# A change to a kernel

A Trainium2 kernel in raw Bass for eight cores. Each change is traced through the code before it is run; then its result is given, and at the end why.

## The inputs

From the reference program:

~~~python
D_MODEL = 1024
BATCH = 1
SEQ = 1024
DEPTH = 1
CHUNK = 64
N_MEM = 256
RMS_EPS = 1e-6
NEG_INF = -1e30
D_FF = 2816
ML_HEADS = 4
ML_DV = D_MODEL // 8
ML_DQK = ML_DV // 2
ML_V_W = ML_HEADS * ML_DV
ML_QK_W = ML_HEADS * ML_DQK
CONV_W = 4
SW_QHEADS = 8
SW_KVHEADS = 2
SW_DH = 64
SW_Q_W = SW_QHEADS * SW_DH
SW_KV_W = SW_KVHEADS * SW_DH
WINDOW = 128
WIN_CHUNKS = WINDOW // CHUNK
ROPE_THETA = 500000.0
ROT_DIM = SW_DH // 4
MX_HEADS = 4
MX_DH = 128
MX_W = MX_HEADS * MX_DH
N_BRANCH = 3
IN_SIZES = (ML_QK_W, ML_QK_W, ML_V_W, ML_HEADS, ML_HEADS, ML_V_W,
            SW_Q_W, SW_KV_W, SW_KV_W, MX_W, N_BRANCH * D_MODEL)
IN_TOTAL = int(sum(IN_SIZES))
IN_SPLITS = [int(s) for s in np.cumsum(IN_SIZES)[:-1]]
kernel_name = "hybrid_mlstm_swa_memattn_macaron"
~~~

The reference program's inputs, by name, type and shape, before any split over the cores:

~~~text
x: float32 [1, 1024, 1024]
mem: float32 [1, 256, 1024]
positions: int32 [1, 1024]
ffn1_norm: float32 [1, 1024]
ffn1_w_in: float32 [1, 1024, 5632]
ffn1_w_out: float32 [1, 2816, 1024]
mix_norm: float32 [1, 1024]
mem_norm: float32 [1, 1024]
w_in: float32 [1, 1024, 5896]
b_gate: float32 [1, 3072]
ml_conv_q: float32 [1, 4, 256]
ml_conv_k: float32 [1, 4, 256]
ml_b_i: float32 [1, 4]
ml_b_f: float32 [1, 4]
ml_out_norm: float32 [1, 512]
sw_q_norm: float32 [1, 64]
sw_k_norm: float32 [1, 64]
sw_sinks: float32 [1, 8]
mx_w_kv: float32 [1, 1024, 1024]
mx_q_norm: float32 [1, 128]
mx_k_norm: float32 [1, 128]
w_br_ml: float32 [1, 512, 1024]
w_br_sw: float32 [1, 512, 1024]
w_br_mx: float32 [1, 512, 1024]
w_out: float32 [1, 1024, 1024]
ffn2_norm: float32 [1, 1024]
ffn2_w_in: float32 [1, 1024, 5632]
ffn2_w_out: float32 [1, 2816, 1024]
~~~

## The kernel

This version passes the check below. Parts that the changes do not touch are left out, as marked.

~~~python
import math
from contextlib import ExitStack
import numpy as np
import concourse.bass as bass
from concourse import mybir
F32 = mybir.dt.float32
F32R = mybir.dt.float32r
I32 = mybir.dt.int32
ALU = mybir.AluOpType
ACT = mybir.ActivationFunctionType
AX = mybir.AxisListType
CORES = 8
P = 128
D = 1024
KD = D // P
T = 1024
HT = T // 2
# ... lines 18 to 26 left out
WIN = 192
# ... lines 28 to 32 left out
NGATE = 6
# ... lines 34 to 43 left out
B_V = B_MEM + 8
B_CQ = B_V + 4
# ... lines 46 to 49 left out
B_MO = B_MQ + 2
B_GATE = B_MO + 4
B_BR = B_GATE + 4 * NGATE
B_OUT = B_BR + 12
B_FFN2 = B_OUT + 8
NB = B_FFN2 + 6 * FG
RAWS, RAWS_OWN, RAWS2 = 4, 8, 17
UNITS_HELD = 4
SPLITS, SPLITS2 = 4, 3
# ... lines 59 to 73 left out
PI_IN = 3.1415925
def win_block(g):
    return B_FFN2 + 4 * g + 2 * max(g - 2, 0)
# ... lines 77 to 92 stand in the diff
def split_index(n):
    i = SPLIT_AT[n]
    if n < B_FFN2:
# ... lines 96 to 102 stand in the diff
FACTOR = {P1: A11, P2: A12, P4: A22}
FIRST_ORDER = (P1, P2, P5, P6, P3, P7, P4)
ORDER = (P1, P5, P6, P7, P2, P3, P4)
# ... lines 106 to 127 left out
UNIT = {_u: _j for _j, _u in enumerate(UNITS)}
# ... lines 129 to 137 left out
OUT_BANK = {P1: 4, P5: 0, P2: 4, P4: 0, P7: 4, P6: 0, P3: 4}
# ... lines 139 to 197 left out
def build(nc, xT, xrows, memT, pos, ceil_d, neg_d, wts, cols_d, const_d, sel_d, bg_d, out):
    with ExitStack() as top:
        def sem(name):
            return top.enter_context(nc.semaphore(name))
        def era(side):
            st = ExitStack()
            def sb(name, shape, dt=F32):
                return st.enter_context(nc.sbuf_tensor(name, shape, dt, side=side))
            return st, sb
# ... lines 207 to 210 left out
        base, sb = era("left")
# ... lines 212 to 214 left out
        over, sb_over = era("left")
# ... lines 216 to 229 left out
        e0, sb = era("left")
        over, sb_over = era("left")
        hs_free = sb_over("hs_free", [P, 7, 4, HT])
        over.close()
        hs_hi = sb("hs_hi", [P, 7, 4, HT], F32R)
        over, sb_over = era("left")
        hs_sums = sb_over("hs_sums", [P, 7, 4, HT])
        over.close()
        hs_lo = sb("hs_lo", [P, 7, 4, HT], F32R)
        e0.close()
        e3, sb = era("left")
        third, fourth = ([sb(f"{n}_{part}", [P, 1024], F32R)[:, :] for part in ("hi", "lo")] for n in ("third", "fourth"))
        whi, wlo = ([x[:, 2 * i:2 * i + 2, :].rearrange("p a b -> p (a b)") for i in range(2)] + [third[o], fourth[o]]
                    for o, x in enumerate((unit_his, unit_los)))
# ... lines 244 to 250 left out
        em_, sb = era("left")
        mh_hi = sb("mh_hi", [P, KD, NMEM], F32R)
        mh_lo = sb("mh_lo", [P, KD, NMEM], F32R)
# ... lines 254 to 261 stand in the diff
        es_, sb = era("left")
        sq = sb("sq", [P, 4, HT])
        acc = sb("acc", [P, 2, HT])
        mem_sqs = sb("mem_sqs", [P, KD * NMEM])
        mem_rs = sb("mem_rs", [P, NMEM])
        es_.close()
        eh.close()
        eo, sb = era("left")
        o_hi = sb("o_hi", [P, KD, P], F32R)
        o_lo = sb("o_lo", [P, KD, P], F32R)
        sel_r = sb("sel_r", [NGATE, NGATE * P], F32R)[:, :]
        bg_hi, bg_lo = (sb(n, [NGATE, HT], F32R)[:, :] for n in ("bg_hi", "bg_lo"))
        raw += [sb(f"raw{RAWS + i}", [P, 1024]) for i in range(RAWS_OWN)]
        right, sb = era("right")
        to_line(sb, "right_edge", LINE - TOP % LINE)
        e1, sb = era("right")
        x1 = sb("x1", [P, KD, T])
        e2m, sb = era("right")
        memx = sb("memx", [P, KD, NMEM])
        e2m.close()
        e2f, sb = era("right")
        sa = sb("sa", [P, 2, HT])
        uf = sb("uf", [P, 2, 2, HT])
        e2u, sb = era("right")
        over, sb_over = era("right")
        us_free = sb_over("us_free", [P, 7, HT])
        over.close()
        us_hi = sb("us_hi", [P, 7, HT], F32R)
        over, sb_over = era("right")
# ... lines 291 to 296 left out
        e2u.close()
        e2f.close()
        e1.close()
        ex, sb = era("right")
        x_tok = sb("x_tok", [P, D])
        m0, sb = era("right")
# ... lines 303 to 312 left out
        r1, sb = era("right")
# ... lines 314 to 318 left out
        r1.close()
        r2, sb = era("right")
        sel = sb("sel", [NGATE, 8 * P])
        bg = sb("bg", [NGATE, HT])
        negrow = sb("negrow", [1, 2 * P])
# ... lines 324 to 330 stand in the diff
        v_win = sb("v_win", [P, 2, P])
        p_mx = sb("p_mx", [P, MXH, NMEM])
        pt_mx = sb("pt_mx", [P, 2 * MXH, P])
        p_sw = sb("p_sw", [P, SWH, P])
# ... lines 335 to 341 stand in the diff
        m_sw, nb_sw, sum_sw, ri_sw, es_in, es = (sb(n, [P, SWH]) for n in ("m_sw", "nb_sw", "sum_sw", "ri_sw", "es_in", "es"))
        r2.close()
# ... lines 344 to 351 stand in the diff
        f_sa = sb("f_sa", [P, 2, FW])
        f_u = sb("f_u", [P, 2, FW])
        whi += [sb(f"whi{SPLITS + i}", [P, 1024], F32R)[:, :] for i in range(SPLITS2)]
        wlo += [sb(f"wlo{SPLITS + i}", [P, 1024], F32R)[:, :] for i in range(SPLITS2)]
# ... lines 356 to 359 left out
        e2, sb = era("right")
        raw += [sb(f"raw{RAWS + i}", [P, 1024]) for i in range(RAWS_OWN, RAWS2)]
        e2.close()
        ex.close()
        right.close()
        ez.close()
        eo.close()
        el.close()
        e3.close()
        base.close()
        def flat(ap):
            return ap.rearrange("p a b -> p (a b)")
# ... lines 372 to 376 left out
        ktok_flat = flat(ktok[:, :, :])
# ... lines 378 to 381 left out
        h_own_parts = [(slice(0, 5), p_mxf[:, 0:5 * WIN].rearrange("p (k n) -> p k n", k=5)),
# ... lines 383 to 402 left out
        bank = [pair[i // 2][:, (i % 2) * HT:(i % 2 + 1) * HT] for i in range(8)]
        raw_loaded = [sem(f"raw_loaded{i}") for i in range(RAWS + RAWS2)]
        hi_by = {e: sem(f"hi_by_{e}") for e in ("pool", "act")}
        lo_by = {e: sem(f"lo_by_{e}") for e in ("pool", "dve")}
        block_done = sem("block_done")
        unit_sum, unit_hi, unit_ready, unit_done, copied, summed = (
            sem(n) for n in ("unit_sum", "unit_hi", "unit_ready", "unit_done", "products_copied", "products_summed"))
        ssq_ready, rms1_ready, rs1_ready, rows_ready = (sem(n) for n in ("ssq_ready", "rms1_ready", "rs1_ready", "rows_ready"))
        hs_filled, hs_kept, hs_used, hs_last, hs_rounded, hs_ready = (
            sem(n) for n in ("hs_filled", "hs_kept", "hs_used", "hs_last", "hs_rounded", "hs_ready"))
        const_in, cols_in, own_in = (
            sem(n) for n in ("const_in", "cols_in", "own_in"))
        x_in = [sem(f"x_in{i}") for i in range(NT)]
        out_done = sem("out_done")
        mem_sq, mem_sum, mem_rms, mem_h, mem_hi, mem_ready = (
            sem(n) for n in ("mem_sq", "mem_sum", "mem_rms", "mem_h", "mem_hi", "mem_ready"))
        h_hi_ready, h_ready, sq_ready, sq_used, sum_ready, rms_ready, rs_ready = (
            sem(n) for n in ("h_hi_ready", "h_ready", "sq_ready", "sq_used", "sum_ready", "rms_ready", "rs_ready"))
        a_silu, uf_ready, u_hi_ready, u_ready, o_full, x_added = (
            sem(n) for n in ("a_silu", "uf_ready", "u_hi_ready", "u_ready", "o_full", "x_added"))
        xt_turned, xt_copied, k_copied = (
            sem(n) for n in ("xt_turned", "xt_copied", "k_copied"))
        z_ready, z_soft, w_arg, rws_arg, rows_exp, cw_turned, cwt_ready = (
            sem(n) for n in ("z_ready", "z_soft", "w_arg", "rws_arg", "rows_exp", "cw_turned", "cwt_ready"))
        own_scaled, own_hi = sem("own_scaled"), sem("own_hi")
        conv_done, k_silu, r1_done = (sem(n) for n in ("conv_done", "k_silu", "r1_done"))
        c_squared, c_sum, c_rms, ck_ready, cv_ready = (
            sem(n) for n in ("c_squared", "c_sum", "c_rms", "ck_ready", "cv_ready"))
        v_full, v_used, kt_turned, kt_copied, state_done, cst_ready = (
            sem(n) for n in ("v_full", "v_used", "kt_turned", "kt_copied", "state_done", "cst_ready"))
        cq_squared, sk_squared, sq_scaled, sq_squared, sv_copied = (
            sem(n) for n in ("cq_squared", "sk_squared", "sq_scaled", "sq_squared", "sv_copied"))
        k_sum, k_rms, k_norm, k_swap, k_ready, stats_done, rq_rms = (
            sem(n) for n in ("k_sum", "k_rms", "k_norm", "k_swap", "k_ready", "stats_done", "rq_rms"))
        sin_arg, rope_ready, q_swap, q_ready = (sem(n) for n in ("sin_arg", "rope_ready", "q_swap", "q_ready"))
# ... lines 438 to 458 stand in the diff
            sem(n) for n in ("f_silu", "f_prod", "f_turned", "f_ut_hi", "f_ut", "f_out", "y_ready"))
        dve_own, act_own = sem("dve_own"), sem("act_own")
        block = top.enter_context(nc.Block())
        def half(t):
            return slice(t * HT, (t + 1) * HT)
        def loaded(n):
            return raw_loaded[raw_slot(n)], 16 * LOADS[n]
        def raw_of(n):
            return raw[raw_slot(n)]
        def split_signal(n):
            return lo_by[lo_engine(n)], LO_COUNT[n]
        def split_slot(n):
            s = split_index(n)[0]
            return whi[s], wlo[s]
        def split_hi(eng, n):
            before = split_index(n)[1]
            if before is not None:
                eng.wait_ge(block_done, before + 1)
            else:
                eng.wait_ge(unit_done, IN_DONE + 2 * max(SPLIT_AT[n] - 1, 0))
            eng.wait_ge(*loaded(n))
            w, r = split_slot(n)[0][:, :], raw_of(n)[:, :]
            if hi_engine(n) == "act":
                eng.activation(w, r, ACT.Copy).then_inc(hi_by["act"], 1)
            else:
                eng.tensor_scalar(w, r, 1.0, 0.0, ALU.mult, ALU.add).then_inc(hi_by["pool"], 1)
        def split_lo(eng, n):
# ... lines 486 to 488 left out
            if n != B_K:
                eng.tensor_tensor(lo[:, :], raw_of(n)[:, :], hi[:, :], ALU.subtract).then_inc(done, 1)
            else:
                wide_hi, wide_raw = (w.rearrange("p (k n) -> p k n", k=KD) for w in (hi[:, :], raw_of(n)[:, :]))
                eng.tensor_tensor(wide_hi[:, :, 64:100], wide_raw[:, :, 0:36], wide_hi[:, :, 0:36], ALU.subtract).then_inc(done, 1)
        def act_splits(act, first, end):
            for n in range(first, end):
                if is_split(n) and hi_engine(n) == "act":
                    split_hi(act, n)
        def dve_splits(dve, first, end):
            for n in range(first, end):
                if is_split(n) and lo_engine(n) == "dve":
                    split_lo(dve, n)
# ... lines 502 to 558 left out
        def round_unit(eng, j):
# ... lines 560 to 567 left out
            eng.activation(unit_slot(j)[0], unit_whole(j), ACT.Copy).then_inc(unit_hi, 1)
        def rest_unit(eng, j):
            eng.wait_ge(unit_hi, j + 1)
            eng.tensor_tensor(unit_slot(j)[1], unit_whole(j), unit_slot(j)[0], ALU.subtract).then_inc(unit_ready, 1)
# ... lines 572 to 601 left out
        def split_x(eng, o):
            k, t = BY_HALF[o]
            eng.wait_ge(h_hi_ready, o + 1)
            eng.scalar_tensor_tensor(h_lo[:, k, half(t)], x1[:, k, half(t)], col("mix", k), h_hi[:, k, half(t)],
                                     ALU.mult, ALU.subtract).then_inc(h_ready, 1)
        @block.sync
        def _(sp):
            def load_first(m):
                if m >= RAWS:
                    sp.wait_ge(*first_split(m - RAWS))
                sp.dma_start(raw[m % RAWS][:, :], wts[m]).then_inc(raw_loaded[m % RAWS], 16)
            def load(n):
                if n >= B_FFN2 + RAWS + RAWS2:
# ... lines 615 to 624 stand in the diff
                    sp.wait_ge(h_own_ready, 1)
                elif n >= RAWS:
                    m = n - RAWS
                    sp.wait_ge(*(split_signal(m) if is_split(m) else (block_done, m + 1)))
                else:
                    sp.wait_ge(*first_split(FIRST + n - RAWS))
                sp.dma_start(raw_of(n)[:, :], wts[FIRST + n]).then_inc(raw_loaded[raw_slot(n)], 16)
            def load_rows(j):
                sp.dma_start(x_rows[:, j, :], xrows[j]).then_inc(x_in[j], 16)
            sp.dma_start(cols[:, :], cols_d).then_inc(cols_in, 16)
# ... lines 635 to 642 left out
            sp.wait_ge(hs_filled, len(FILLS))
            for k in range(KD):
                sp.dma_start(x1[:, k, :], xT[:, k, :]).then_inc(x_in[k], 16)
            for m in range(RAWS, FIRST):
                load_first(m)
            sp.wait_ge(unit_done, UNIT["in", NF - 1, P5] + 1)
            sp.dma_start(cst[:, :], const_d).then_inc(const_in, 16)
            for n in range(RAWS):
                load(n)
            sp.wait_ge(u_ready, len(U_READY))
            sp.dma_start(memx[:, :, :], memT).then_inc(cols_in, 16)
            for n in LOAD_ORDER[RAWS:]:
                load(n)
            for i in range(2):
                sp.wait_ge(y_ready, i + 1)
                sp.dma_start(out[:, half(i)], y_out[:, half(i)]).then_inc(out_done, 16)
            sp.wait_ge(out_done, 32)
        @block.gpsimd
        def _(pool):
# ... lines 662 to 667 left out
            def last_operand(k):
                pool.wait_ge(hs_ready, k + 1)
                first, second = hs_sums[:, P4, k, :], hs_sums[:, P6, k, :]
                pool.tensor_tensor(first, first, second, ALU.subtract).then_inc(hs_last, 1)
# ... lines 672 to 707 left out
        def _(pe):
            def passes(dst, w_hi, w_lo, m_hi, m_lo, first, last):
                pe.matmul(dst, w_hi, m_hi, start=first, stop=False)
                pe.matmul(dst, w_hi, m_lo, start=False, stop=False)
                return pe.matmul(dst, w_lo, m_hi, start=False, stop=last)
# ... lines 713 to 715 left out
            def row_weight(n, c):
                hi, lo = split_slot(n)
                return hi[:, half(c)], lo[:, half(c)]
# ... lines 719 to 742 left out
            def part_of_product(tile, i, k):
                hi, lo = unit_slot(UNIT["in", tile, i])
                w = slice(k * P, (k + 1) * P)
                dst = bank[product_bank(tile, i)]
# ... lines 747 to 796 left out
            def product_out(p, i):
# ... lines 798 to 801 left out
                for d in range(4):
# ... lines 803 to 811 left out
                    dst = bank[OUT_BANK[i] + d]
# ... lines 813 to 922 left out
            for b in range(4):
# ... lines 924 to 939 left out
                for late in {0: (), 1: (0, 1)}.get(b, (b,)):
                    for c in range(2):
                        mm = values(late, c, NT - 1)
                    mm.then_inc(block_done, 1)
            def own_group(into, first, n, first_token, tokens):
                pe.wait_ge(*loaded(n))
                pe.wait_ge(v_used, V_BANK.index(into) + 1)
                dst = bank[into][:, first:first + tokens]
# ... lines 948 to 950 left out
                mm.then_inc(block_done, 1)
# ... lines 952 to 957 left out
            pe.wait_ge(h_own_ready, 1)
# ... lines 959 to 969 left out
            pe.wait_ge(*loaded(n))
# ... lines 971 to 974 left out
            mm.then_inc(block_done, 1)
# ... lines 976 to 986 left out
            pe.matmul(bank[1][:, 256:256 + WIN], blk64, k_sq, start=True, stop=True).then_inc(k_sum, 1)
# ... lines 988 to 997 left out
            pe.matmul(bank[6][:, 256:256 + WIN], perm, k_win[:, :], start=True, stop=True).then_inc(k_swap, 1)
            def gate_group(g):
                dst = bank[g % 2]
# ... lines 1001 to 1005 left out
                    pe.wait_ge(own_scaled, 3)
                for part in (bg_hi, bg_lo):
# ... lines 1008 to 1020 stand in the diff
            pe.wait_ge(*mo_done)
            pe.wait_ge(ck_ready, 1)
# ... lines 1023 to 1027 left out
            pe.matmul(bank[3], perm, flat(q_sw[:, :, :]), start=True, stop=True).then_inc(q_swap, 1)
            gate_group(1)
            def turn_mx(first, end):
                pe.wait_ge(*mx_prob)
# ... lines 1032 to 1053 left out
            pe.wait_ge(*sw_prob)
# ... lines 1055 to 1057 left out
            pe.wait_ge(*mx_pt)
# ... lines 1059 to 1068 left out
            pe.wait_ge(*mq_ready)
# ... lines 1070 to 1074 left out
            pe.wait_ge(*sw_pt)
# ... lines 1076 to 1088 left out
            pe.wait_ge(*sc_ready)
            pe.wait_ge(*qd_ready)
            pe.wait_ge(*y_c_done)
# ... lines 1092 to 1094 left out
            pe.wait_ge(*y_b_done)
# ... lines 1096 to 1098 left out
                               start=False, stop=h == 3, skip_group_check=True)
            mm.then_inc(ml_by_pe, 1)
            gate_group(5)
# ... lines 1102 to 1108 stand in the diff
                for t in range(2):
# ... lines 1110 to 1119 stand in the diff
                if t == 0:
                    pe.wait_ge(*t_arg)
                for k in range(4):
                    mm = pe.transpose(bank[6 + t][:, k * P:(k + 1) * P], mg[:, t, k * P:(k + 1) * P], ident)
                mm.then_inc(mt_turned, 1)
            def turn_x2(t):
                pe.wait_ge(x2_ready, t + 1)
                for k in range(4):
                    mm = pe.transpose(bank[6 + t][:, k * P:(k + 1) * P], x_tok[:, (4 * t + k) * P:(4 * t + k + 1) * P], ident)
                mm.then_inc(h2_turned, 1)
# ... lines 1130 to 1141 stand in the diff
            def project(q):
                for c in range(2):
                    n = wout_block(q) + c
                    pe.wait_ge(*split_signal(n))
                    if c == 0:
                        pe.wait_ge(f_ut, q + 1)
                    for t in range(2):
                        mm = passes(bank[6 + t], ut_hi[:, q % 2, c, :], ut_lo[:, q % 2, c, :], *row_weight(n, t),
# ... lines 1150 to 1152 left out
                    mm.then_inc(block_done, 1)
# ... lines 1154 to 1160 left out
            for g in range(FG):
                if g >= 4:
                    pe.wait_ge(f_prod, g - 3)
                for b in range(4):
                    n = win_block(g) + b
                    pe.wait_ge(*split_signal(n))
# ... lines 1167 to 1171 left out
                    mm.then_inc(block_done, 1)
# ... lines 1173 to 1184 left out
        def _(act):
# ... lines 1186 to 1197 left out
            def keep_fill(f):
# ... lines 1199 to 1201 left out
                if col == 0:
                    act.activation(hs_hi[:, (P1, P2)[k // 4], k % 4, :], b, ACT.Copy, scale=gain).then_inc(hs_kept, 1)
                elif k < 4:
                    act.activation(hs_sums[:, P7, k, :], b, ACT.Copy, scale=gain).then_inc(hs_kept, 1)
# ... lines 1206 to 1373 left out
            act.wait_ge(block_done, B_V + 4)
            act.wait_ge(h_own_ready, 1)
            for k, own in h_own_parts:
                act.activation(o_hi[:, k, :], own[:, :, WIN - P:WIN], ACT.Copy).then_inc(own_hi, 1)
            act.wait_ge(own_in, 64)
            act.activation(sel_r, sel[:, 0:NGATE * P], ACT.Copy).then_inc(own_hi, 1)
            act.activation(bg_hi, bg[:, :], ACT.Copy).then_inc(own_hi, 1)
            act.wait_ge(block_done, B_CQ + 4)
# ... lines 1382 to 1384 left out
            act.activation(ktok_flat[:, 0:8 * P], wide[3], ACT.Copy).then_inc(kt_copied, 1)
            act.wait_ge(block_done, B_SK + 1)
            act.activation(k_win[:, :], bank[1][:, 0:WIN], ACT.Copy)
            act.activation(k_sq, bank[1][:, 0:WIN], ACT.Square).then_inc(sk_squared, 1)
            act.wait_ge(kt_turned, 2)
            act.activation(ktok_flat[:, 8 * P:2 * NPRE * P], wide[3][:, 0:(2 * NPRE - 8) * P], ACT.Copy).then_inc(kt_copied, 1)
            act.wait_ge(sq_scaled, 1)
            act.activation(sq_sq, bank[2], ACT.Square).then_inc(sq_squared, 1)
            act.wait_ge(block_done, B_SV + 1)
            act.activation(flat(v_win[:, :, :]), bank[3][:, 0:2 * P], ACT.Copy).then_inc(sv_copied, 1)
# ... lines 1395 to 1398 left out
            act.activation(k_rstd, bank[1][:, 256:256 + WIN], ACT.Sqrt, bias=col("eps"), scale=1.0 / 64).then_inc(k_rms, 1)
            act.wait_ge(mq_conv, 2)
            act.activation(ml_q[:, :, :], q_acc, ACT.Silu).then_inc(ml_by_act, 1)
            act_splits(act, *G(0, 0, 2))
            act.wait_ge(block_done, B_MO + 4)
            act.activation(flat(y_a[:, :, :]), bank[5], ACT.Sigmoid).then_inc(ml_by_act, 1)
            act_splits(act, *G(0, 2, 4))
            def gate(g):
                act.wait_ge(block_done, B_GATE + 4 * g + 4)
                act.activation(gates[:, g, :], bank[g % 2], ACT.Sigmoid).then_inc(gate_done, 1)
            act_splits(act, *G(1, 0, 3))
            gate(0)
            act.wait_ge(*mx_bias)
# ... lines 1412 to 1414 left out
            ins.then_inc(mx_by_act, 1)
            act_splits(act, *G(1, 3, 4))
            act_splits(act, *G(2, 0, 3))
            gate(1)
            act.wait_ge(*mx_turned)
            act.activation(pt_mxf, wide[2], ACT.Copy).then_inc(mx_by_act, 1)
            act.wait_ge(*sw_bias)
# ... lines 1422 to 1426 left out
            ins.then_inc(sw_by_act, 1)
            act_splits(act, *G(2, 3, 4))
            act_splits(act, *G(3, 0, 3))
            gate(2)
# ... lines 1431 to 1442 stand in the diff
            act.activation(ml_e, ml_e, ACT.Exp).then_inc(ml_by_act, 1)
            act_splits(act, *G(4, 3, 4))
            act_splits(act, *G(5, 0, 3))
            gate(4)
            act.wait_ge(*numden)
            chain(act.activation(num_sb, bank[2], ACT.Copy))
# ... lines 1449 to 1464 stand in the diff
            act.wait_ge(ms2_ready, 3)
            act.activation(norm_s[:, 0:1], norm_s[:, 1:2], ACT.Sqrt, bias=col("eps"), scale=1.0 / D).then_inc(rms2_ready, 1)
            def copy_u(q):
                act.wait_ge(f_turned, q + 1)
                if q >= 2:
                    act.wait_ge(block_done, wout_block(q - 2) + 2)
                act.activation(flat(ut_hi[:, q % 2, :, :]), bank[4 + q % 2][:, 0:FW], ACT.Copy).then_inc(f_ut_hi, 1)
            for g in range(FG):
                n = win_block(g)
                act_splits(act, *splits_of(g))
                act.wait_ge(block_done, n + 4)
# ... lines 1476 to 1482 left out
            act_splits(act, NB - 2, NB)
            copy_u(FG - 1)
        @block.vector
        def _(dve):
# ... lines 1487 to 1491 left out
            def turn_x():
                for q in (Q_T1, Q_T2):
                    for d in range(4):
# ... lines 1495 to 1497 left out
                        dve.tensor_tensor(part, one, two, ALU.subtract).then_inc(x_added, 1)
            def turn_back():
                for q in (Q_T1, Q_T2):
                    for d in range(4):
                        whole, part = quadrant(Q_E, d), quadrant(q, d)
                        dve.wait_ge(x_added, X_OUT)
                        dve.tensor_tensor(part, whole, part, ALU.subtract if q == Q_T1 else ALU.add).then_inc(x_added, 1)
# ... lines 1505 to 1693 left out
            dve.wait_ge(block_done, B_K + 1)
# ... lines 1695 to 1701 left out
            dve.sem_inc(z_ready, 1)
            chain(dve.scalar_tensor_tensor(irow[:, :], irow[:, :], col("bi", 0, 0, 4), mrow[:, :], ALU.add, ALU.add))
            def copy_k(f):
                for t in range(2):
                    dve.wait_ge(block_done, B_K + f + 2)
# ... lines 1707 to 1726 left out
            chain(dve.tensor_tensor(rws[:, 0, :], lrow[:, OWN:T], mrow[:, OWN:T], ALU.subtract))
# ... lines 1728 to 1742 left out
            chain(dve.tensor_copy(flat(cwt[:, :, :]), bank[4][:, 0:NT * MLH]))
# ... lines 1744 to 1746 left out
            for k, own in h_own_parts:
                ins = dve.tensor_tensor(own, h_hi[:, k, T - WIN:T], h_lo[:, k, T - WIN:T], ALU.add)
            chain(ins)
            last = rs2[:, 1, HT - WIN:HT].unsqueeze(1)
# ... lines 1751 to 1757 stand in the diff
            chain(dve.scalar_tensor_tensor(gains[:, 1:2], col("mxq"), float(P) ** -0.5, col("mxk"), ALU.mult, ALU.mult))
            dve.wait_ge(c_rms, 1)
            chain(dve.reciprocal(c_rstd, c_rstd))
            dve.wait_ge(c_squared, 1)
            dve.scalar_tensor_tensor(flat(ck[:, :, :]), flat(ck[:, :, :]), gains[:, 1:2], c_rstd, ALU.mult, ALU.mult).then_inc(ck_ready, 1)
# ... lines 1763 to 1765 left out
            for table, turn in ((rope_s, 0.0), (rope_c, 0.25)):
                chain(dve.tensor_scalar(turns, angle, 1.0 / (2 * math.pi), turn, ALU.mult, ALU.add))
                chain(dve.tensor_scalar(turns, turns, ROUND, ROUND, ALU.add, ALU.subtract))
# ... lines 1769 to 1780 left out
            for t in range(NT):
# ... lines 1782 to 1787 left out
                else:
                    dve.wait_ge(block_done, B_V + 4)
                    dve.tensor_scalar(flat(vs[:, :, :]), bank[V_BANK[t]], rst[:, t:t + 1], None, ALU.mult).then_inc(v_used, 1)
            for k, own in h_own_parts:
                dve.wait_ge(own_hi, 1 if k.start == 0 else 2)
                dve.tensor_tensor(o_lo[:, k, :], own[:, :, WIN - P:WIN], o_hi[:, k, :], ALU.subtract).then_inc(own_scaled, 1)
            dve.wait_ge(own_hi, 4)
            dve.tensor_tensor(bg_lo, bg[:, :], bg_hi, ALU.subtract).then_inc(own_scaled, 1)
            dve.wait_ge(block_done, B_SQ + 4)
            dve.tensor_scalar(flat(q_sw[:, :, :]), bank[2], gains[:, 0:1], None, ALU.mult).then_inc(sq_scaled, 1)
            dve.wait_ge(block_done, B_MQ + 2)
# ... lines 1799 to 1814 left out
            dve.wait_ge(*mq_silu)
            dve.tensor_scalar(ml_q[:, :, :], ml_q[:, :, :], 64 ** -0.5, None, ALU.mult).then_inc(ml_by_dve, 1)
# ... lines 1817 to 1831 left out
            dve.wait_ge(*mo_done)
# ... lines 1833 to 1836 left out
            dve.scalar_tensor_tensor(nb_mx[:, :], m_mx[:, :], -1.0, rq[:, 0:4], ALU.mult, ALU.mult).then_inc(mx_by_dve, 1)
            dve.wait_ge(q_swap, 1)
            own_s, own_c = (t[:, WIN - P:WIN].unsqueeze(1).broadcast_to([P, 4, P]) for t in (rope_s, rope_c))
# ... lines 1840 to 1843 left out
            dve_splits(dve, *G(1, 2, 4))
            dve.wait_ge(*mx_exp)
            chain(dve.reciprocal(ri_mx[:, :], sum_mx[:, :]))
            dve.tensor_tensor(p_mx[:, :, :], p_mx[:, :, :], ri_mx[:, :].unsqueeze(2).broadcast_to([P, MXH, NMEM]), ALU.mult
                              ).then_inc(mx_by_dve, 1)
            dve_splits(dve, *G(2, 0, 3))
# ... lines 1850 to 1856 left out
            dve.tensor_tensor(es_in[:, :], sink, m_sw[:, :], ALU.subtract).then_inc(sw_by_dve, 1)
            dve_splits(dve, *G(2, 3, 4))
            dve.wait_ge(*sw_exp)
            chain(dve.tensor_tensor(sum_sw[:, :], sum_sw[:, :], es[:, :], ALU.add))
            chain(dve.reciprocal(ri_sw[:, :], sum_sw[:, :]))
            dve.tensor_tensor(p_sw[:, :, :], p_sw[:, :, :], ri_sw[:, :].unsqueeze(2).broadcast_to([P, SWH, P]), ALU.mult
                              ).then_inc(sw_by_dve, 1)
            dve_splits(dve, *G(3, 0, 3))
            dve.wait_ge(*kq_done)
# ... lines 1866 to 1871 stand in the diff
                ins = dve.tensor_scalar(ml_e[:, h * P:(h + 1) * P], bank[6][:, h * P:(h + 1) * P], cwt[:, NT - 1, h:h + 1], 0.0, ALU.add, ALU.min)
            ins.then_inc(ml_by_dve, 1)
# ... lines 1874 to 1893 stand in the diff
            for t in range(2):
                dve.wait_ge(block_done, B_BR + 4 + 2 * t + 2)
                gated_product(mg[:, t, :], 4 + t, bank[4 + t])
# ... lines 1897 to 1908 stand in the diff
                dve.tensor_tensor(h2_f[:, 4 * t:4 * t + 4, :], by_tile(bank[6 + t]),
                                  gain[:, 4 * t:4 * t + 4].unsqueeze(2).broadcast_to([P, 4, P]), ALU.mult).then_inc(h2_gain, 1)
                dve.wait_ge(h2_hi_ready, t + 1)
                dve.tensor_tensor(h2_lo[:, 4 * t:4 * t + 4, :], h2_f[:, 4 * t:4 * t + 4, :], h2_hi[:, 4 * t:4 * t + 4, :], ALU.subtract
# ... lines 1913 to 1918 left out
            def split_ut(q):
                dve.wait_ge(f_ut_hi, q + 1)
                dve.tensor_tensor(flat(ut_lo[:, q % 2, :, :]), bank[4 + q % 2][:, 0:FW], flat(ut_hi[:, q % 2, :, :]), ALU.subtract).then_inc(f_ut, 1)
            for g in range(FG):
                dve_splits(dve, *splits_of(g))
# ... lines 1924 to 1930 left out
            dve_splits(dve, NB - 2, NB)
            split_ut(FG - 1)
            for t in range(2):
                if t == 0:
                    dve.wait_ge(f_out, 1)
                else:
                    dve.wait_ge(block_done, NB)
                dve.scalar_tensor_tensor(y_out[:, half(t)], bank[6 + t], 0.5, x_tok[:, half(t)], ALU.mult, ALU.add).then_inc(y_ready, 1)
# ... lines 1939 to 2057 left out
~~~

## The check

Each version is built for the chip and then run in the instruction-level simulator with its race detector on. The run must end, and the outputs must be finite and agree with the reference within bounds. A version can fail by a data race, a semaphore race, a deadlock, NaN or inf, wrong values, a read of memory that it has not written, or a refusal by the build. The simulator fills memory that was never written with NaN and refuses most reads of bytes that still belong to an earlier tile.

## Change 1, to the kernel above

~~~diff
--- before.py
+++ after.py
@@ -77,16 +77,14 @@
 def wout_block(q):
     return B_FFN2 + 4 * min(q + 3, FG) + 2 * q
 def is_split(n):
-    if n < B_CQ:
-        return True
-    if B_GATE <= n < B_BR:
-        return (n - B_GATE) % 4 < 3
-    return n >= B_FFN2
+    return n < B_CQ or n >= B_GATE
 SPLIT_BLOCKS = [_b for _b in range(NB) if is_split(_b)]
 SPLIT_AT = {_b: _i for _i, _b in enumerate(SPLIT_BLOCKS)}
 def hi_engine(n):
     return "pool" if n < B_MEM + 4 else "act"
 def lo_engine(n):
+    if B_BR <= n < B_FFN2:
+        return ("dve", "pool")[(n - B_BR) % 2]
     return "pool" if n < B_CQ or n < B_FFN2 and SPLIT_AT[n] % 3 == 2 else "dve"
 def raw_slot(n):
     return (FIRST + n) % RAWS if n < B_FFN2 else (RAWS + n - B_FFN2) % (RAWS + RAWS2)
@@ -96,7 +94,10 @@
         return SPLITS - 1 - i % SPLITS, SPLIT_BLOCKS[i - SPLITS] if i >= SPLITS else None
     i -= SPLIT_AT[B_FFN2]
     slots = SPLITS + SPLITS2
-    return (SPLITS + i) % slots, n - slots if i >= slots else B_BR - 1
+    s = (SPLITS + i) % slots
+    if i >= slots:
+        return s, n - slots
+    return s, B_BR - 1 if s >= SPLITS else max(m for m in SPLIT_BLOCKS[:SPLIT_AT[B_FFN2]] if split_index(m)[0] == s)
 A_ROWS, B_ROWS = 0, 1
 A11, A12, A21, A22 = ((which, k) for which in (A_ROWS, B_ROWS) for k in range(2))
 P1, P2, P5, P6, P7, P3, P4 = range(7)
@@ -254,8 +255,8 @@
         em_.close()
         el, sb = era("left")
         gates = sb("gates", [P, NGATE, HT])
-        y_c = sb("y_c", [P, 4, P])
-        y_b = sb("y_b", [P, 4, P])
+        y_c = sb("y_c_lo", [P, 4, P], F32R)
+        y_b = sb("y_b_lo", [P, 4, P], F32R)
         eh, sb = era("left")
         h_hi = sb("h_hi", [P, KD, T], F32R)
         h_lo = sb("h_lo", [P, KD, T], F32R)
@@ -324,7 +325,6 @@
         q_mx = sb("q_mx", [P, 4, P])
         q_sw = sb("q_sw", [P, 4, P])
         q_rot = sb("q_rot", [P, 4, P])
-        h_67 = sb("h_67", [P, 2, P])
         k_win = sb("k_win", [P, WIN])
         rope_c = sb("rope_c", [P, WIN])
         rope_s = sb("rope_s", [P, WIN])
@@ -335,7 +335,10 @@
         pt_sw = sb("pt_sw", [P, SWH, P])
         ml_q = sb("ml_q", [P, 2, P])
         ks = sb("ks", [P, MLH, P])
-        y_a = sb("y_a", [P, 4, P])
+        over, sb_over = era("right")
+        y_a = sb_over("y_a", [P, 4, P])
+        over.close()
+        y_a_lo = sb("y_a_lo", [P, 4, P], F32R)
         gains = sb("gains", [P, 2])
         rq = sb("rq", [P, 12])
         m_mx, nb_mx, sum_mx, ri_mx = (sb(n, [P, MXH]) for n in ("m_mx", "nb_mx", "sum_mx", "ri_mx"))
@@ -344,8 +347,14 @@
         m0.close()
         ez, sb = era("left")
         mg = sb("mg", [P, 2, HT])
-        mtmp = sb("mtmp", [P, 2, HT])
-        mt = sb("mt", [P, KD, P])
+        over, sb_over = era("left")
+        mtmp = sb_over("mtmp", [P, 2, HT])
+        over.close()
+        mt_lo = sb("mt_lo", [P, KD, P], F32R)
+        mt_hi = sb("mt_hi", [P, KD, P], F32R)
+        over, sb_over = era("left")
+        y_hi = sb_over("y_hi", [P, 3, 4, P], F32R)
+        over.close()
         h2_f = sb("h2_f", [P, KD, P])
         h2_hi = sb("h2_hi", [P, KD, P], F32R)
         h2_lo = sb("h2_lo", [P, KD, P], F32R)
@@ -438,21 +447,21 @@
         mx_by_pe, mx_by_act, mx_by_dve = sem("mx_by_pe"), sem("mx_by_act"), sem("mx_by_dve")
         sw_by_pe, sw_by_act, sw_by_dve = sem("sw_by_pe"), sem("sw_by_act"), sem("sw_by_dve")
         mx_scores, mx_turned, mx_out = ((mx_by_pe, i) for i in (1, 2, 3))
-        mx_exp, mx_pt, y_c_done = ((mx_by_act, i) for i in (1, 2, 3))
-        mx_bias, mx_prob = ((mx_by_dve, i) for i in (1, 2))
+        mx_exp, mx_pt, y_c_hi = ((mx_by_act, i) for i in (1, 2, 3))
+        mx_bias, mx_prob, y_c_done = ((mx_by_dve, i) for i in (1, 2, 3))
         sw_scores, sw_turned, sw_out = ((sw_by_pe, i) for i in (1, 2, 3))
-        sw_exp, sw_pt, y_b_done = ((sw_by_act, i) for i in (1, 2, 3))
-        sw_bias, sw_prob = ((sw_by_dve, i) for i in (1, 2))
+        sw_exp, sw_pt, y_b_hi = ((sw_by_act, i) for i in (1, 2, 3))
+        sw_bias, sw_prob, y_b_done = ((sw_by_dve, i) for i in (1, 2, 3))
         gate_done = sem("gate_done")
         mq_conv, ks_ready = sem("mq_conv"), sem("ks_ready")
         ml_by_pe = sem("ml_by_pe")
         ml_by_act = sem("ml_by_act")
         ml_by_dve = sem("ml_by_dve")
         kq_done, b_rows, numden, ms_done = ((ml_by_pe, i) for i in range(1, 5))
-        mq_silu, mo_done, em_copied, e_exp, den_abs, d2_ready, t_root = ((ml_by_act, i) for i in range(1, 8))
-        mq_ready, qd_ready, e_arg, sc_ready, dn_ready, t_arg, y_a_done = ((ml_by_dve, i) for i in range(1, 8))
-        gated, mt_turned, mt_ready, x2_ready, h_own_ready = (
-            sem(n) for n in ("gated", "mt_turned", "mt_ready", "x2_ready", "h_own_ready"))
+        mq_silu, mo_done, em_copied, e_exp, den_abs, d2_ready, t_root, y_a_hi = ((ml_by_act, i) for i in range(1, 9))
+        mq_ready, qd_ready, e_arg, sc_ready, dn_ready, t_arg, y_a_made, y_a_done = ((ml_by_dve, i) for i in range(1, 9))
+        gated, mt_turned, mt_rounded, mt_ready, x2_ready, h_own_ready = (
+            sem(n) for n in ("gated", "mt_turned", "mt_rounded", "mt_ready", "x2_ready", "h_own_ready"))
         ms2_ready, rms2_ready, ffn2_rs_ready, h2_turned, h2_gain, h2_hi_ready, h2_ready = (
             sem(n) for n in ("ms2_ready", "rms2_ready", "ffn2_rs_ready", "h2_turned", "h2_gain", "h2_hi_ready", "h2_ready"))
         f_silu, f_prod, f_turned, f_ut_hi, f_ut, f_out, y_ready = (
@@ -615,10 +624,10 @@
                     m = n - RAWS - RAWS2
                     sp.wait_ge(*(split_signal(m) if is_split(m) else (block_done, m + 1)))
                 elif n >= B_FFN2 + RAWS2:
-                    sp.wait_ge(block_done, B_FFN2)
+                    sp.wait_ge(*split_signal(max(m for m in range(B_OUT, B_FFN2) if raw_slot(m) == raw_slot(n))))
                 elif n >= B_FFN2 + RAWS_OWN:
                     for signal in (((kt_turned, 2), (ks_ready, 1)), ((kt_turned, 2), (ks_ready, 1)), (mx_scores,), (mx_out,),
-                                   (y_a_done,))[min(n - B_FFN2 - RAWS_OWN, 4)]:
+                                   (y_a_made,))[min(n - B_FFN2 - RAWS_OWN, 4)]:
                         sp.wait_ge(*signal)
                 elif n >= B_FFN2:
                     sp.wait_ge(block_done, B_V + 4)
@@ -1008,13 +1017,10 @@
                     pe.matmul(dst, sel_r[:, g * P:(g + 1) * P], part, start=part is bg_hi, stop=False)
                 for b in range(4):
                     n = B_GATE + 4 * g + b
-                    pe.wait_ge(*(split_signal(n) if is_split(n) else loaded(n)))
+                    pe.wait_ge(*split_signal(n))
                     for c in range(2):
                         k = 2 * b + c
-                        if is_split(n):
-                            mm = passes(dst, o_hi[:, k, :], o_lo[:, k, :], *row_weight(n, c), False, False)
-                        else:
-                            mm = pe.matmul(dst, h_67[:, c, :], raw_of(n)[:, half(c)], start=False, stop=c == 1)
+                        mm = passes(dst, o_hi[:, k, :], o_lo[:, k, :], *row_weight(n, c), False, k == KD - 1)
                     mm.then_inc(block_done, 1)
             gate_group(0)
             pe.wait_ge(mq_conv, 2)
@@ -1102,7 +1108,7 @@
             pe.wait_ge(*den_abs)
             pe.wait_ge(*em_copied)
             pe.matmul(bank[6], ones, sqn, start=True, stop=True).then_inc(ml_by_pe, 1)
-            for i, (y, y_done) in enumerate(((y_c, y_c_done), (y_b, y_b_done), (y_a, y_a_done))):
+            for i, (y, y_done) in enumerate(((y_c, y_c_done), (y_b, y_b_done), (y_a_lo, y_a_done))):
                 pe.wait_ge(*y_done)
                 if i == 1:
                     pe.wait_ge(gate_done, NGATE)
@@ -1110,10 +1116,10 @@
                     dst = bank[(4, 0, 2)[i] + t]
                     for p in range(2):
                         n = B_BR + 4 * i + 2 * t + p
-                        pe.wait_ge(*loaded(n))
+                        pe.wait_ge(*split_signal(n))
                         for c in range(2):
                             k = 2 * p + c
-                            mm = pe.matmul(dst, y[:, k, :], raw_of(n)[:, half(c)], start=k == 0, stop=k == 3)
+                            mm = passes(dst, y_hi[:, i, k, :], y[:, k, :], *row_weight(n, c), k == 0, k == 3)
                         mm.then_inc(block_done, 1)
             for t in range(2):
                 pe.wait_ge(gated, t + 1)
@@ -1130,12 +1136,12 @@
             for t in range(2):
                 for p in range(4):
                     n = B_OUT + 4 * t + p
-                    pe.wait_ge(*loaded(n))
+                    pe.wait_ge(*split_signal(n))
                     for c in range(2):
                         k = 2 * p + c
                         if t == 0 and k % 4 == 0:
                             pe.wait_ge(mt_ready, k // 4 + 1)
-                        mm = pe.matmul(bank[t], mt[:, k, :], raw_of(n)[:, half(c)], start=k == 0, stop=k == KD - 1)
+                        mm = passes(bank[t], mt_hi[:, k, :], mt_lo[:, k, :], *row_weight(n, c), k == 0, k == KD - 1)
                     mm.then_inc(block_done, 1)
                     if t == 1 and p == 1:
                         turn_x2(0)
@@ -1431,12 +1437,12 @@
             act.wait_ge(*sw_turned)
             act.activation(flat(pt_sw[:, :, :]), wide[3], ACT.Copy).then_inc(sw_by_act, 1)
             act.wait_ge(*mx_out)
-            act.activation(flat(y_c[:, :, :]), bank[2], ACT.Copy).then_inc(mx_by_act, 1)
+            act.activation(flat(y_hi[:, 0, :, :]), bank[2], ACT.Copy).then_inc(mx_by_act, 1)
             act_splits(act, *G(3, 3, 4))
             act_splits(act, *G(4, 0, 3))
             gate(3)
             act.wait_ge(*sw_out)
-            act.activation(flat(y_b[:, :, :]), bank[3], ACT.Copy).then_inc(sw_by_act, 1)
+            act.activation(flat(y_hi[:, 1, :, :]), bank[3], ACT.Copy).then_inc(sw_by_act, 1)
             act.wait_ge(*b_rows)
             act.activation(em_sb, bank[7], ACT.Copy).then_inc(ml_by_act, 1)
             act.wait_ge(*e_arg)
@@ -1449,16 +1455,25 @@
             act.activation(sqn, num_sb, ACT.Square)
             act.activation(dabs, bank[3], ACT.Abs).then_inc(ml_by_act, 1)
             act_splits(act, *G(5, 3, 4))
+            act_splits(act, B_BR, B_BR + 3)
             gate(5)
+            act_splits(act, B_BR + 3, B_BR + 4)
             act.wait_ge(*dn_ready)
             act.activation(em_sb, em_sb, ACT.Square, scale=EPS ** 0.5).then_inc(ml_by_act, 1)
             act.wait_ge(*t_arg)
             act.activation(t_sb, t_sb, ACT.Sqrt).then_inc(ml_by_act, 1)
+            act_splits(act, B_BR + 4, B_BR + 9)
+            act.wait_ge(*y_a_made)
+            act.activation(flat(y_hi[:, 2, :, :]), flat(y_a[:, :, :]), ACT.Copy).then_inc(ml_by_act, 1)
+            act_splits(act, B_BR + 9, B_OUT + 3)
             for t in range(2):
                 act.wait_ge(mt_turned, t + 1)
-                act.activation(flat(mt[:, 4 * t:4 * t + 4, :]), bank[6 + t], ACT.Copy).then_inc(mt_ready, 1)
-            act_splits(act, B_FFN2, B_FFN2 + 6)
+                act.activation(flat(mt_hi[:, 4 * t:4 * t + 4, :]), bank[6 + t], ACT.Copy).then_inc(mt_rounded, 1)
+            act_splits(act, B_OUT + 3, B_FFN2)
+            act_splits(act, B_FFN2, B_FFN2 + SPLITS2)
             for t in range(2):
+                if t:
+                    act_splits(act, B_FFN2 + SPLITS2, B_FFN2 + 6)
                 act.wait_ge(h2_gain, t + 1)
                 act.activation(h2_hi[:, 4 * t:4 * t + 4, :], h2_f[:, 4 * t:4 * t + 4, :], ACT.Copy).then_inc(h2_hi_ready, 1)
                 act.activation(y_out[:, half(t)], x_tok[:, half(t)], ACT.Square, accum_out=h2_ms[:, t:t + 1]).then_inc(ms2_ready, 1)
@@ -1751,7 +1766,7 @@
             for k, own in h_own_parts:
                 ins = dve.tensor_tensor(own, own, last.broadcast_to([P, k.stop - k.start, WIN]), ALU.mult)
             chain(ins)
-            dve.tensor_copy(h_67[:, :, :], h_own_parts[1][1][:, 1:3, WIN - P:WIN]).then_inc(h_own_ready, 1)
+            dve.sem_inc(h_own_ready, 1)
             dve.wait_ge(k_silu, 2)
             dve.sem_inc(r1_done, 1)
             chain(dve.tensor_scalar(gains[:, 0:1], col("swq"), 64 ** -0.5, None, ALU.mult))
@@ -1866,6 +1881,8 @@
             dve.wait_ge(cst_ready, 1)
             dve.tensor_tensor(qd, ml_q[:, :, :], by_tile(bank[4][:, 0:2 * P]), ALU.mult).then_inc(ml_by_dve, 1)
             dve_splits(dve, *G(3, 3, 4))
+            dve.wait_ge(*y_c_hi)
+            dve.tensor_tensor(flat(y_c[:, :, :]), bank[2], flat(y_hi[:, 0, :, :]), ALU.subtract).then_inc(mx_by_dve, 1)
             dve_splits(dve, *G(4, 0, 3))
             dve.wait_ge(*b_rows)
             for h in range(MLH):
@@ -1874,20 +1891,28 @@
             dve.wait_ge(*e_exp)
             chain(dve.tensor_tensor(by_tile(ml_e), by_tile(ml_e), mask.unsqueeze(1).broadcast_to([P, MLH, P]), ALU.mult))
             dve.tensor_tensor(ml_e, ml_e, bank[5], ALU.mult).then_inc(ml_by_dve, 1)
+            dve.wait_ge(*y_b_hi)
+            dve.tensor_tensor(flat(y_b[:, :, :]), bank[3], flat(y_hi[:, 1, :, :]), ALU.subtract).then_inc(sw_by_dve, 1)
             dve_splits(dve, *G(4, 3, 4))
             dve_splits(dve, *G(5, 0, 3))
             dve.wait_ge(*den_abs)
             dve.wait_ge(*em_copied)
             dve.tensor_tensor(em_sb, em_sb, dabs, ALU.max).then_inc(ml_by_dve, 1)
             dve_splits(dve, *G(5, 3, 4))
+            dve_splits(dve, B_BR, B_BR + 4)
             dve.wait_ge(*ms_done)
             dve.wait_ge(*d2_ready)
             chain(dve.scalar_tensor_tensor(t_sb, bank[6], 1.0 / P, em_sb, ALU.mult, ALU.add))
             dve.tensor_scalar(t_sb, t_sb, 2.0 ** -116, 2.0 ** 117, ALU.max, ALU.min).then_inc(ml_by_dve, 1)
+            dve_splits(dve, B_BR + 4, B_BR + 8)
             dve.wait_ge(*t_root)
             chain(dve.reciprocal(t_sb, t_sb))
             chain(dve.tensor_tensor(num_sb, num_sb, t_sb, ALU.mult))
             dve.tensor_tensor(flat(y_a[:, :, :]), flat(y_a[:, :, :]), num_sb, ALU.mult).then_inc(ml_by_dve, 1)
+            dve_splits(dve, B_BR + 8, B_BR + 10)
+            dve.wait_ge(*y_a_hi)
+            dve.tensor_tensor(flat(y_a_lo[:, :, :]), flat(y_a[:, :, :]), flat(y_hi[:, 2, :, :]), ALU.subtract).then_inc(ml_by_dve, 1)
+            dve_splits(dve, B_BR + 10, B_OUT)
             def gated_product(dst, gate, src):
                 return dve.tensor_tensor(dst, gates[:, gate, :], src, ALU.mult)
             dve.wait_ge(gate_done, NGATE)
@@ -1897,12 +1922,20 @@
                 chain(gated_product(mtmp[:, t, :], 2 + t, bank[t]))
                 chain(dve.tensor_tensor(mg[:, t, :], mg[:, t, :], mtmp[:, t, :], ALU.add))
             for t in range(2):
+                dve_splits(dve, B_OUT + 2 * t, B_OUT + 2 * t + 2)
                 dve.wait_ge(block_done, B_BR + 8 + 2 * t + 2)
                 chain(gated_product(mtmp[:, t, :], t, bank[2 + t]))
                 dve.tensor_tensor(mg[:, t, :], mg[:, t, :], mtmp[:, t, :], ALU.add).then_inc(gated, 1)
-            dve_splits(dve, B_FFN2, B_FFN2 + 6)
+            for t in range(2):
+                dve.wait_ge(mt_rounded, t + 1)
+                dve.tensor_tensor(flat(mt_lo[:, 4 * t:4 * t + 4, :]), bank[6 + t], flat(mt_hi[:, 4 * t:4 * t + 4, :]), ALU.subtract
+                                  ).then_inc(mt_ready, 1)
+            dve_splits(dve, B_OUT + 4, B_FFN2)
+            dve_splits(dve, B_FFN2, B_FFN2 + SPLITS2)
             gain = row_of("ffn2")
             for t in range(2):
+                if t:
+                    dve_splits(dve, B_FFN2 + SPLITS2, B_FFN2 + 6)
                 dve.wait_ge(block_done, B_OUT + 4 * t + 4)
                 dve.tensor_tensor(x_tok[:, half(t)], x_tok[:, half(t)], bank[t], ALU.add).then_inc(x2_ready, 1)
                 dve.wait_ge(h2_turned, t + 1)
~~~

### Trace

1. Hunks in order.
- `is_split` now covers all 24 gate blocks, the 12 B_BR blocks and the 8 B_OUT blocks. `lo_engine` alternates dve/pool over B_BR..B_FFN2.
- `split_index`: the first seven FFN2 splits wait on `B_BR - 1` (slots 4 to 6) or on the last earlier user of the slot (slots 0 to 3).
- `y_c`, `y_b` become F32R residuals. `h_67` goes. `y_a` shares bytes with `y_a_lo`, `mtmp` with `mt_lo`, and `y_hi` with `h2_f` plus half of `h2_hi`.
- Semaphores: `y_c_done`, `y_b_done` move to DVE values of 3; `y_a_hi` is ml_by_act 8; `y_a_made`, `y_a_done` are ml_by_dve 7, 8; `mt_rounded` is new.
- SP waits: FFN2 loads 17 to 20 wait on a split signal; raw slots from 12 on wait on `y_a_made`.
- PE: gate, branch and output matmuls use `passes`. ACT and DVE get hi/lo work and reordered splits.

2. Space. `mg`, `mtmp`, `mt` took 12 KiB; `mg`, `mt_lo`, `mt_hi` take 12 KiB. `y_hi` is 6 KiB over the 12 KiB of `h2_f`, `h2_hi`, `h2_lo`. The right side shrinks by 1 KiB. No growth.

3. Does the 1 KiB shift move a live tensor under a prefetched raw buffer? Nine buffers of 4 KiB lie after `x_tok`, over the m0 era and, only if that were short enough, r2. Up to `negrow`, r2 takes 7 KiB; q_mx, q_sw, q_rot bring it to 13 KiB, so only tensors 13 KiB or more into r2 move. The early waits (`kt_turned`, `ks_ready`, `mx_scores`, `mx_out`) cover the first 16 KiB after `x_tok`. A moved tensor enters that range only if m0 is under 3 KiB. The m0 lines are left out, but the waits on the key and memory-score signals fit larger tenants there. `y_a` now starts 35.25 KiB into r2 and the buffers end 36 KiB after m0 begins, so an m0 of 0.75 KiB clears it. No fault in the printed code.

4. Are the k = 6, 7 operands present without `h_67`? The old copy took `[:, 1:3]` of the second part for k = 6, 7, so that part holds k = 5 to 7. `o_hi[:, k, :]` and `o_lo[:, k, :]` are written for both parts; gate_group waits `own_scaled, 3`. `h_own_ready` is now a `sem_inc` after `chain(ins)`; later users of `chain` results rely on the same wait for completion. Closed.

5. Slots and counts. B_BR+j uses a four-slot ring and waits for the split four places earlier: B_BR+0 waits gate 5 block 0, B_BR+8 waits B_BR+4, B_OUT+7 waits B_OUT+3. FFN2 i = 0, 1, 2 take slots 4, 5, 6; i = 3 takes slot 0 and waits for one of B_OUT+4..7, the last four users. i = 7 returns to slot 4 and waits `n - 7`. ACT ranges rise: BR 0-3, 3-4, 4-9, 9 to OUT+3, OUT+3 to FFN2, then 0-3, 3-6. DVE ranges rise also. The prefix counts hold if LO_COUNT and pool's loop follow `lo_engine`; those lines are left out.

6. Raw reuse. Loads FFN2+17..20 use raw slots 0 to 3; the four blocks B_OUT+4..7 cover those slots once each. The lo split is the last reader, and it follows the hi split. Closed.

7. PSUM under `y_c` and `y_b`. ACT writes `y_hi[:, 0]` from bank 2, inc mx_by_act 3; DVE waits `y_c_hi`, reads bank 2, inc mx_by_dve 3. PE waits the renamed `y_c_done` before the numerator goes to bank 2. Bank 3 goes the same way with `y_b_done`. Each DVE subtract has one PSUM and one SBUF input, so the Trainium skill's PSUM page (one PSUM tensor input per VectorE instruction) is met, and the semaphores keep two engines off one bank.

8. `y_hi` bytes. In the left era o_hi through the own raws take 8 + 3 + 4 + 32 = 47 KiB; mg, mtmp, mt_hi end at 59, so `y_hi` is 59 to 65 KiB, over the tail of `h_lo` and the start of `sq`. Their readers precede `mx_out`. `y_hi` also ends about 88 KiB under the right edge, well below the live e2 buffers, which reach 40 KiB. r2 would need to reach that deep to meet it; `x_tok` (4 KiB), m0 (about 41 KiB) and the r2 tensors (about 38 KiB) together reach about 83 KiB. Reuse as `h2_f` comes after `block_done, B_OUT + 4`, hence after every PE read of `y_hi`; `h2_hi` waits `h2_gain`.

9. `y_a_lo` in place: DVE makes `y_a` (7), ACT rounds it (8), DVE waits `y_a_hi`, then subtracts at equal addresses and incs 8. PE waits `y_a_done`. `mt_lo` over `mtmp`: `mt_lo[0:4]` is the bytes of `mtmp[:, 0, :]`, whose last read incs `gated` to 1; `mt_rounded` 1 follows `mt_turned` 1 follows `gated` 1. t = 1 is alike with 2. Bank 6+t is rewritten by turn_x2 only after `x2_ready`, later on DVE than the `mt_lo` reads.

10. Deadlock in the tail? ACT BR 0-2 wait gate 5 blocks 0-2; G(5,3) hi is issued before. gate(5), BR+3, dn_ready, t_arg follow; DVE gives dn_ready before G(5,3) and BR lo, and `t_arg` before BR+4. DVE lo BR+4, +6 need ACT hi after `t_root`, which needs only `t_arg`. ACT BR+8 needs block BR+4, whose lo precedes `y_a_made`. ACT then waits `y_a_made`; DVE reaches it after BR+6 and next needs lo BR+8 only (BR+9 is pool), already rounded. OUT+0 needs BR+8, which needs `y_a_done`, given before DVE asks for BR+10. OUT+2 needs BR+10 and precedes `mt_turned`; OUT+4 needs block OUT+0, which needs `mt_ready` 1 and lo OUT+0, both earlier. FFN2+3 may need OUT+7; turn_x2(0) needs `x2_ready` 1, issued before DVE's FFN2+3 lo. No cycle.

11. Deadlock in the gates? The fourth block of each group is now split: ACT issues G(4,3) after `b_rows` and `e_arg`, and DVE passes G(3,3) after `kq_done`. PE must place groups 3 and 4 after those matmuls. Those gate_group calls are left out. The G(g,3,4) calls stand at points that fit such an order; the risk stays open.

12. F32R operands: `y_hi`, the residuals, `mt_hi`, `mt_lo` and weights are all F32R, written by ACT or DVE before `passes`. In the branch and output matmuls start is k == 0 on the first pass and stop on the last.

13. Weighing: every printed access closes. The riskiest new access is `y_hi` over `h2_f`, closed by `dve.wait_ge(block_done, B_OUT + 4 * t + 4)`. The remaining doubt is a hang from pool's unseen split loop or the unseen gate order. The forecast is a pass.

Verdict before the run: it passes the check (chance of passing: 75 in 100).

### Result

The version passed the check. It also gave the right result on a Trainium2 chip.

## Why change 1 passed

A near version deadlocked:

~~~text
DeadlockException: Deadlock detected!
simulate(): machine quiescent with 47 timeline(s) still parked — deadlock:
  core 0 I-10414: parked on SemWait { wait: SyncWait { sync_type: semaphore, id: 122, ant_name: Some("hi_by_act"), wait_mode: sem_ge_imm, wait_value: Some(57), wait_reg: None }, receive_overhead_ns: 7 }
  core 0 I-10625: parked on SemWait { wait: SyncWait { sync_type: semaphore, id: 96, ant_name: Some("barrier_Pool_Activation_PE_DVE_SP_gather"), wait_mode: sem_ge_imm, wait_value: Some(4), wait_reg: None }, receive_overhead_ns: 8 }
[cut]
~~~

From that version to this one:

~~~diff
--- before.py
+++ after.py
@@ -1471,6 +1471,8 @@
                 act.activation(flat(mt_hi[:, 4 * t:4 * t + 4, :]), bank[6 + t], ACT.Copy).then_inc(mt_rounded, 1)
             act_splits(act, B_OUT + 3, B_FFN2)
-            act_splits(act, B_FFN2, B_FFN2 + 6)
+            act_splits(act, B_FFN2, B_FFN2 + SPLITS2)
             for t in range(2):
+                if t:
+                    act_splits(act, B_FFN2 + SPLITS2, B_FFN2 + 6)
                 act.wait_ge(h2_gain, t + 1)
                 act.activation(h2_hi[:, 4 * t:4 * t + 4, :], h2_f[:, 4 * t:4 * t + 4, :], ACT.Copy).then_inc(h2_hi_ready, 1)
@@ -1930,7 +1932,9 @@
                                   ).then_inc(mt_ready, 1)
             dve_splits(dve, B_OUT + 4, B_FFN2)
-            dve_splits(dve, B_FFN2, B_FFN2 + 6)
+            dve_splits(dve, B_FFN2, B_FFN2 + SPLITS2)
             gain = row_of("ffn2")
             for t in range(2):
+                if t:
+                    dve_splits(dve, B_FFN2 + SPLITS2, B_FFN2 + 6)
                 dve.wait_ge(block_done, B_OUT + 4 * t + 4)
                 dve.tensor_tensor(x_tok[:, half(t)], x_tok[:, half(t)], bank[t], ALU.add).then_inc(x2_ready, 1)
~~~

The most fragile place is the slot ring at the start of FFN2. `SPLITS2` is 3, so FFN2+0 to +2 take fresh slots 4, 5, 6 and, besides their own load, wait only for `B_BR - 1`. FFN2+3 to +5 take slots 0, 1, 2, and `split_hi` waits for `block_done` of each slot's last user. The last users of the four old slots are B_OUT+4 to +7, so at least one of the three is B_OUT+6 or +7. PE runs those two only after `turn_x2(0)`, which waits for `x2_ready` 1.

In the near version DVE ran `dve_splits(dve, B_FFN2, B_FFN2 + 6)` before the loop that gives `x2_ready`. The cycle: DVE waits for ACT's rounding, ACT for `block_done`, PE for `x2_ready`, which DVE has not reached. The message shows an instruction parked on `hi_by_act` at 57; it names no engine. In the printed code `split_hi` on ACT adds 8 + 24 + 12 + 8 = 52 before FFN2, so 57 is the rounding of FFN2+4, and `lo_engine` gives that block's subtract to DVE.

Here both engines stop at `B_FFN2 + SPLITS2` and take the other three under `if t:`. DVE's t = 0 trip gives `x2_ready` 1 first, so PE finishes B_OUT+6 and +7; ACT's gives `h2_hi_ready` 1, which DVE's t = 0 trip itself waits for. Both hunks move together; moving only one was not run. The deciding rule is that ACT and DVE run their queues strictly in order, as the Trainium skill's page "PSUM — Partial Sum Buffer" states; the deadlock message fits it.

The trace in hindsight. The forecast was right. Step 10 decided it: "turn_x2(0) needs `x2_ready` 1, issued before DVE's FFN2+3 lo" is the order that the near version lacked. Step 13 instead called `y_hi` over `h2_f` the riskiest access.
Step 1 is false in "raw slots from 12 on wait on `y_a_made`": 12 is the offset from `B_FFN2`, and (4 + 12) % 21 gives raw slot 16, so slots 16 to 20.
Step 12 is false in "written by ACT or DVE" for the weights: `lo_engine` gives Pool the residual of every second block from `B_BR` to `B_FFN2`, and of some gate blocks.
Steps 3, 5, 8 and 11 leaned on left-out lines: the m0 size, `LO_COUNT` with pool's loop, and the gate order on PE. The pass settles the doubts of steps 11 and 13 about a hang for this build.

To carry over. When split work is queued ahead on an in-order engine, find the last user of each reused slot and check that this user does not itself need a later instruction of the same engine.
